# A change to a kernel

A Trainium2 kernel in Tile. Each change is traced through the code before it is run; then its result is given, and at the end why.

## The inputs

From the reference program:

~~~python
D_MODEL = 1024
BATCH = 1
SEQ = 512
DEPTH = 1
CTX_LEN = 256
GRID_W = 64
N_HEADS = 8
HEAD_DIM = 64
D_ATT = N_HEADS * HEAD_DIM
WIN_ROWS_MAX = 8
WIN_COLS = 16
D_CONV = 512
CONV_WIDTH = 31
N_GROUPS = 4
EXPERTS_PER_GROUP = 8
N_EXPERTS = N_GROUPS * EXPERTS_PER_GROUP
TOP_K_IN_GROUP = 2
D_EXPERT = 512
MOE_BLOCK = 128
NORM_EPS = 1e-6
NEG_INF = -1e30
Q0 = 0
K0 = Q0 + D_ATT
V0 = K0 + D_ATT
GLU0 = V0 + D_ATT
GA0 = GLU0 + 2 * D_CONV
GB0 = GA0 + D_MODEL
D_IN = GB0 + D_MODEL
CHUNK = 64
Q_BLOCK = 2 * CHUNK
N_FOX_HEADS = 8
N_SB_HEADS = 8
FOX_WIDTH = N_FOX_HEADS * HEAD_DIM
SB_WIDTH = N_SB_HEADS * HEAD_DIM
MIX_WIDTH = FOX_WIDTH + SB_WIDTH
IN_COLS = 3 * FOX_WIDTH + N_FOX_HEADS + 3 * SB_WIDTH
PEER_HEADS = 8
PEER_N_KEYS = 128
PEER_N_EXPERTS = PEER_N_KEYS * PEER_N_KEYS
PEER_TOPK = 16
PEER_D_KEY = 256
PEER_HALF = PEER_D_KEY // 2
PEER_TOKEN_BLOCK = 128
N_MOD = 6
EPS = 1e-6
_drawn_inputs = setup_inputs
def setup_inputs(seed=0):
    out = dict(first_inputs(seed))
    for name, value in second_inputs(seed + 1).items():
        if name != "x":
            out[name + "_2"] = value
    return out
def setup_inputs(seed=0):
    import zlib
    import numpy as np
    out = dict(_drawn_inputs(seed))
    spreads = {}
    factors = {'b_mod': 3.417,
     'norm_mix': 6.575,
     'rpb': 8.0,
     'conv_b': 7.935,
     'conv_ln_g': 7.16,
     'conv_ln_b': 8.0,
     'norm_ffn': 3.116,
     'b_router_group': 6.872,
     'b_router_expert': 8.0}
    for name, (base, spread) in spreads.items():
        noise = np.random.default_rng([zlib.crc32(name.encode()), seed]).standard_normal(out[name].shape)
        drawn = base * np.exp(spread * noise) if base else spread * noise
        out[name] = __import__('jax').numpy.asarray(drawn.astype(out[name].dtype))
    for name, factor in factors.items():
        out[name] = (out[name] * factor).astype(out[name].dtype)
    return out
~~~

## The kernel

This version passes the check below. Parts that the changes do not touch are left out, as marked.

~~~python
import itertools
from contextlib import ExitStack
import numpy as np
import concourse.bass as bass
import concourse.tile as tile
from concourse import mybir
from concourse.bass import ds
F32 = mybir.dt.float32
F32R = mybir.dt.float32r
BF = mybir.dt.bfloat16
I32 = mybir.dt.int32
U32 = mybir.dt.uint32
# ... lines 13 to 16 left out
T = 512
D = 1024
KD = 8
# ... lines 20 to 65 left out
class Loader:
# ... lines 67 to 77 left out
    def add(self, key, ap, pools=("A",)):
        self.units.append((key, ap, pools))
    def pump(self):
        while self.next < len(self.units):
            key, ap, allowed = self.units[self.next]
# ... lines 83 to 93 left out
            self.live[key] = e
            self.next += 1
    def has(self, key):
        return key in self.live
    def get(self, key):
        return self.live[key][0]
    def free(self, key):
        self.live.pop(key)[1] = False
        for _, _, fifo in self.pools.values():
# ... lines 103 to 105 left out
class Splitter:
# ... lines 107 to 112 left out
    def add_cols(self, key, k, parts, only=None):
        n = UNIT // k // parts
        for i in range(parts) if only is None else (only,):
            self.todo.append((key, k, 0, k, i * n, (i + 1) * n, i == parts - 1))
    def add_rows(self, key, k, parts, only=None):
        n = k // parts
        for i in range(parts) if only is None else (only,):
            self.todo.append((key, k, i * n, (i + 1) * n, 0, UNIT // k, i == parts - 1))
# ... lines 121 to 126 left out
    def pump(self, limit):
        while self.todo and len(self.ready) < limit:
            if self.todo[0] is None:
                return
            key, k, k0, k1, lo, hi, last = self.todo[0]
            if self.pool is None or not self.ld.has(key):
                return
            self.todo.pop(0)
            v = self.ld.get(key).rearrange("p (k n) -> p k n", k=k)[:, k0:k1, lo:hi]
            H = self.pool.tile([128, k1 - k0, hi - lo], F32R, name="wH", tag="wH", bufs=self.ahead + 1)
            L = self.pool.tile([128, k1 - k0, hi - lo], F32R, name="wL", tag="wL", bufs=self.ahead + 1)
            self.kern.split(H, L, v, self.low)
            if last:
                self.ld.free(key)
            self.ready.append((key, H, L))
    def get(self, key, pump=True):
        self.pump(1)
        k, H, L = self.ready.pop(0)
        assert k == key, (k, key)
# ... lines 146 to 148 left out
class Fill:
    def __init__(self, gens, total):
        self.g = itertools.chain.from_iterable(gens)
        self.left = total
        self.credit = 0.0
    def run(self, us):
        self.credit += us
        while self.credit > 0:
            c = next(self.g, None)
            if c is None:
                self.left = 0.0
                self.credit = 0.0
                return
            self.credit -= c
            self.left -= c
    def finish(self):
        self.run(1e9)
class Kern:
# ... lines 167 to 189 left out
    def split(self, H, L, x, low="v"):
        self.nc.scalar.copy(H, x)
        (self.nc.vector if low == "v" else self.nc.gpsimd).tensor_tensor(out=L, in0=x, in1=H, op=OP.subtract)
    def mm3(self, ps, a, b, start, stop, skip=False):
        te = self.nc.tensor
        te.matmul(ps, a[0], b[0], start=start, stop=False, skip_group_check=skip)
        te.matmul(ps, a[0], b[1], start=False, stop=False, skip_group_check=skip)
        te.matmul(ps, a[1], b[0], start=False, stop=stop, skip_group_check=skip)
# ... lines 198 to 213 left out
    def rms(self, ps_pool, sm, x, n):
        nc = self.nc
        ss = ps_pool.tile([128, n], F32, name="ss", tag="st", bufs=1)
        for k in range(KD):
            sq = sm.tile([128, n * 128], F32, name="sq", tag="sq", bufs=2)
            nc.scalar.activation(sq, x[:, k], AF.Square)
            for j in range(n):
                nc.tensor.matmul(ss[:, j:j + 1], sq[:, j * 128:(j + 1) * 128], self.c("ones")[:, 0:1],
# ... lines 222 to 224 left out
    def modulated(self, sm, x, bc, n, a, sh, H, L, hf=None):
# ... lines 226 to 232 left out
        for k in range(KD):
            t = sm.tile([128, n * 128], F32, name="mt", tag="sq", bufs=2)
# ... lines 235 to 275 left out
    def plan(self):
# ... lines 277 to 282 left out
        if "b1" in on:
# ... lines 284 to 290 left out
            for u in range(6, 10):
                ld.add(("in", u), ap["w_in"][u])
                sp.add_cols(("in", u), 8, 2)
                for _ in range(4):
# ... lines 295 to 343 left out
        if "peer" in on:
            seen = set()
            for s in self.peer_plan():
# ... lines 347 to 350 left out
                key = ({"q": "wq", "d": "d", "u": "u"}[s[0]], i)
                if key not in seen:
                    seen.add(key)
                    ld.add(key, ap[{"q": "w_q", "d": "t_dn", "u": "t_up"}[s[0]]][i])
                if s[0] == "q":
                    sp.add_cols(key, 8, 2, half)
                else:
                    sp.add_rows(key, 16 if s[0] == "d" else 2, 2, half)
# ... lines 359 to 366 left out
    def mod_unit(self, which, u, ps, sm):
# ... lines 368 to 377 left out
        sb = sm.tile([128, 256], F32, name="modsb", tag="modsb", bufs=2)
        nc.scalar.copy(sb, pt[:, :256])
        self.mod_pend = (which, u, sb)
    def mod_flush(self, ps, pt=None):
# ... lines 382 to 384 left out
        which, u, sb = self.mod_pend
# ... lines 386 to 389 left out
        for h in range(2):
            nc.tensor.matmul(pm[:, h, :], sb[:, h * 128:(h + 1) * 128], self.c("msel"), start=True, stop=True)
# ... lines 392 to 397 left out
                                    in1=self.p("b_ada")[:, 2 * u:2 * u + 2], op=OP.add)
    def mul_cols(self, out, g, sc):
        self.nc.vector.scalar_tensor_tensor(out, sc, 1.0, g, op0=OP.add, op1=OP.mult)
    def debug_start(self):
        nc = self.nc
        with ExitStack() as es:
            ps = es.enter_context(self.tc.tile_pool(name="psd", bufs=1, space=PSUM))
            sm = es.enter_context(self.tc.tile_pool(name="smd", bufs=1))
            self.mod_start(sm)
            for u in range(24):
                self.mod_unit("m1", u, ps, sm)
            for u in range(24):
                self.mod_unit("m2", u, ps, sm)
            self.mod_flush(ps)
        self.xT = self.xp.tile([128, KD, T], F32, name="xT", tag="xT")
        nc.scalar.dma_start(out=self.xT, in_=self.ap["x_dbg"])
    def do_b1(self):
        nc, tc, ap = self.nc, self.tc, self.ap
        with ExitStack() as es:
            hp = es.enter_context(tc.tile_pool(name="h", bufs=1))
            sm = es.enter_context(tc.tile_pool(name="sm", bufs=1))
            self.mod_start(sm)
            wp = es.enter_context(tc.tile_pool(name="w", bufs=1))
            self.sp.use(wp)
            ap_ = es.enter_context(tc.tile_pool(name="att", bufs=1))
            hH = hp.tile([128, KD, T], F32R, name="hH", tag="hH")
            hL = hp.tile([128, KD, T], F32R, name="hL", tag="hL")
            x = self.xp.tile([128, KD, T], F32, name="xT", tag="xT")
            for k in range(2):
                nc.scalar.dma_start(out=x[:, 4 * k:4 * k + 4], in_=ap["x"][:, 4 * k:4 * k + 4])
            with ExitStack() as qs:
                qkv = qs.enter_context(tc.tile_pool(name="qkv", bufs=1))
                qT = qkv.tile([128, 4, T], F32, name="qT")
                kT = qkv.tile([128, 4, T + CTX], F32, name="kT")
                v = qkv.tile([128, 6, 512], F32, name="v")
                with tc.tile_pool(name="hc", bufs=1) as hcp, tc.tile_pool(name="ps1", bufs=1, space=PSUM) as ps:
                    cx = ap_.tile([128, KD, CTX], F32, name="cx", tag="u")
                    nc.scalar.dma_start(out=cx, in_=ap["ctx"])
                    hcH = ap_.tile([128, KD, CTX], F32R, name="hcH", tag="attH")
                    hcL = ap_.tile([128, KD, CTX], F32R, name="hcL", tag="attL")
                    bc = self.rms(ps, sm, x, 4)
                    rb = hcp.tile([128, T], F32, name="rb")
                    nc.scalar.copy(rb, bc)
                    bc = self.rms(ps, sm, cx, 2)
                    rbc = hcp.tile([128, CTX], F32, name="rbc")
                    nc.scalar.copy(rbc, bc)
                    for u in range(8):
                        self.mod_unit("m1", u, ps, sm)
                    self.mod_flush(ps)
                    self.mul_cols(self.amul, self.p("norm_mix"), self.mod1[:, 8:16, 0])
                    self.mul_cols(self.amulc, self.p("norm_mix"), self.mod1[:, 8:16, 1])
                    self.modulated(sm, x, rb, 4, self.amul, self.mod1[:, 0:8, 0], hH, hL)
                    for m in range(8):
                        if m == 2:
                            self.modulated(sm, cx, rbc, 2, self.amulc, self.mod1[:, 0:8, 1], hcH, hcL)
                        H, L = self.sp.get(("in", m // 2))
                        pt = ps.tile([128, T], F32, name="pt", tag="mm", bufs=2)
                        for k in range(KD):
                            self.mm3(pt, (H[:, k], L[:, k]), (hH[:, k], hL[:, k]), k == 0, k == KD - 1)
                        if m < 4:
                            nc.scalar.mul(qT[:, m], pt, 0.125)
                        else:
                            pc = ps.tile([128, CTX], F32, name="pc", tag="mod", bufs=1)
                            for k in range(KD):
                                self.mm3(pc, (H[:, k], L[:, k]), (hcH[:, k], hcL[:, k]), k == 0, k == KD - 1)
                            nc.scalar.copy(kT[:, m - 4, :T], pt)
                            nc.scalar.copy(kT[:, m - 4, T:], pc)
                    for _ in self.value_steps(("in", 4), ps, (hH, hL), v, (hcH, hcL), "mm"):
                        pass
                u_t = ap_.tile([128, 4, T + 30], F32, name="u", tag="u")
                attH = ap_.tile([128, 4, T], F32R, name="attH", tag="attH")
                attL = ap_.tile([128, 4, T], F32R, name="attL", tag="attL")
# ... lines 470 to 482 stand in the diff
                    for k in range(8):
                        H, L = w[k // 4]
                        self.mm3(pv[:, j - j0], (s[0][:, k, o:o + 128], s[1][:, k, o:o + 128]),
                                 (H[:, k % 4], L[:, k % 4]), k == 0 and j == j0, k == 7, skip=True)
                        if k % 2:
                            yield 0.66
                self.evac(v[:, j0:j0 + 2, u * 256:(u + 1) * 256], pv)
    def dmaj_steps(self, key, h, ps, out, kn=8, tag="fl", pump=True):
        H, L = self.sp.get(key, pump)
        pt = ps.tile([128, T], F32, name="pt", tag=tag, bufs=2)
        for k in range(kn):
            self.mm3(pt, (H[:, k], L[:, k]), (h[0][:, k], h[1][:, k]), k == 0, k == kn - 1)
            yield 0.66
        out(pt)
    def dmaj(self, key, h, ps, kn=8):
        H, L = self.sp.get(key)
        pt = ps.tile([128, T], F32, name="pt", tag="mm", bufs=2)
        for k in range(kn):
            self.mm3(pt, (H[:, k], L[:, k]), (h[0][:, k], h[1][:, k]), k == 0, k == kn - 1)
        return pt
    def attention1(self, hH, hL, qT, kT, v, u_t, attH, attL, wp, sm):
        nc, tc, ap = self.nc, self.tc, self.ap
        with tc.tile_pool(name="a1", bufs=1) as a1, tc.tile_pool(name="ps2", bufs=1, space=PSUM) as ps:
            def glu(m):
                pt = self.dmaj(("in", 6 + m // 2), (hH, hL), ps)
                if m < 4:
                    nc.scalar.copy(u_t[:, m, 15:15 + T], pt)
                else:
                    sg = sm.tile([128, T], F32, name="sg", tag="sq", bufs=2)
                    nc.scalar.activation(sg, pt, AF.Sigmoid)
                    nc.vector.tensor_tensor(out=u_t[:, m - 4, 15:15 + T], in0=u_t[:, m - 4, 15:15 + T],
                                            in1=sg, op=OP.mult)
            fill = []
            m = 8
            for g in range(8):
                fill.append(lambda g=g: glu(g))
                for _ in range(2):
                    fill.append(lambda m=m: self.mod_unit("m1", m, ps, sm))
                    m += 1
            for m in range(8):
                fill.append(lambda m=m: self.mod_unit("m2", m, ps, sm))
            bias = self.xp.tile([128, 4, 14, 64], F32, name="bias", tag="xT")
            def load_bias(h):
                nc.gpsimd.dma_start(out=bias[:, h % 4], in_=ap["rpbx"][h])
                nc.gpsimd.tensor_tensor(out=bias[:, h % 4], in0=bias[:, h % 4],
                                        in1=self.c("band").unsqueeze(1).to_broadcast([128, 14, 64]), op=OP.add)
            def scores(hp, i):
                loc = [ps.tile([128, T], F32, name=f"loc{s}", tag=f"loc{s}") for s in range(2)]
                cxs = [ps.tile([128, CTX], F32, name=f"cxs{s}", tag=f"cxs{s}") for s in range(2)]
                q = [qT[64 * s:64 * s + 64, hp, i * 128:(i + 1) * 128] for s in range(2)]
                for s in range(2):
                    nc.tensor.matmul(loc[s], q[s], kT[64 * s:64 * s + 64, hp, :T], start=True, stop=True)
                for s in range(2):
                    nc.tensor.matmul(cxs[s], q[s], kT[64 * s:64 * s + 64, hp, T:], start=True, stop=True)
                off = 6 - 2 * i
                res = []
                m1 = a1.tile([128, 8], F32, name="m1", tag="m1", bufs=2)
                for s in range(2):
                    nc.vector.tensor_reduce(out=m1[:, 2 + s:3 + s], in_=cxs[s], axis=AX.X, op=OP.max)
                    P = a1.tile([128, T + CTX], F32, name="P", tag="P", bufs=4)
                    nc.vector.tensor_tensor_reduce(
                        out=P[:, :T], in0=loc[s],
                        in1=bias[:, (2 * hp + s) % 4].rearrange("p b c -> p (b c)")[:, off * 64:(off + 8) * 64],
                        scale=1.0, scalar=-3e38, op0=OP.add, op1=OP.max, accum_out=m1[:, s:s + 1])
                    nc.vector.tensor_scalar(m1[:, 4 + s:5 + s], m1[:, s:s + 1], m1[:, 2 + s:3 + s], -1.0,
                                            op0=OP.max, op1=OP.mult)
                    s1 = a1.tile([128, 4], F32, name="s1", tag="s1", bufs=4)
                    nc.scalar.activation(P[:, T:], cxs[s], AF.Exp, bias=m1[:, 4 + s:5 + s], accum_out=s1[:, 1:2])
                    nc.scalar.activation(P[:, :T], P[:, :T], AF.Exp, bias=m1[:, 4 + s:5 + s], accum_out=s1[:, 0:1])
                    res.append((P, s1))
                return res
# ... lines 554 to 569 left out
            def pv(hp, i, PTs):
                if i == 0:
                    pvs[hp] = ps.tile([128, T], F32, name="pv", tag="pv")
# ... lines 573 to 585 left out
            nf = len(fill)
            done = 0
            pend = None
            for n, (hp, i) in enumerate(steps):
# ... lines 590 to 595 left out
                while done < mid:
                    fill[done]()
                    done += 1
                PTs = turn(hp, i, Ps)
                while done < goal:
                    fill[done]()
                    done += 1
                pv(hp, i, PTs)
    def merge(self, hp, hH, hL, u_t, attH, attL, ap_, wp, sm):
        nc, tc, ap = self.nc, self.tc, self.ap
        with tc.tile_pool(name="mg", bufs=1) as mg, tc.tile_pool(name="ps3", bufs=1, space=PSUM) as ps:
# ... lines 607 to 623 left out
            def step(n):
                for _ in range(n):
                    next(conv, None)
            m2 = 8
            h = (hH, hL)
# ... lines 629 to 645 left out
            for _ in conv:
                pass
# ... lines 648 to 667 left out
            for k in range(4):
# ... lines 669 to 671 left out
                self.split(yH[:, k], yL[:, k], y[:, k])
            zH = hp.tile([128, KD, T], F32R, name="zH", tag="hH")
            zL = hp.tile([128, KD, T], F32R, name="zL", tag="hL")
            for m in range(8):
# ... lines 676 to 678 left out
                self.split(zH[:, m], zL[:, m], gB[:, m])
# ... lines 680 to 684 left out
    def do_moe(self):
        nc, tc, ap, ld = self.nc, self.tc, self.ap, self.ld
        x = self.xT
        with ExitStack() as es:
            mp = es.enter_context(tc.tile_pool(name="moe", bufs=1))
            hH = mp.tile([128, 4, D], F32R, name="htH")
            hL = mp.tile([128, 4, D], F32R, name="htL")
# ... lines 692 to 698 left out
            with tc.tile_pool(name="rt", bufs=1) as rp, tc.tile_pool(name="psr", bufs=1, space=PSUM) as ps:
# ... lines 700 to 703 left out
                for j in range(4):
                    for c in range(2):
# ... lines 706 to 709 left out
                        self.split(hH[:, j, o], hL[:, j, o], t1.rearrange("p a b -> p (a b)"))
            with ExitStack() as e2:
# ... lines 712 to 716 left out
                for quad in range(8):
                    xg = self.dispatch(wk, ps, hH, hL, lambda j, k: slot[:, k, j, quad:quad + 1], 256)
# ... lines 719 to 727 left out
            self.overflow(mp, hH, hL, over, orow, grow, blk)
# ... lines 729 to 833 left out
    def dispatch(self, wk, ps, hH, hL, slot, n):
# ... lines 835 to 842 left out
        for k0 in range(0, KD, g):
            pt = ps.tile([128, g, n], F32, name="pd", tag="pd", bufs=2)
            for k in range(k0, k0 + g):
                for j in range(4):
                    for i, h in enumerate((hH, hL)):
# ... lines 848 to 916 left out
    def overflow(self, mp, hH, hL, over, orow, grow, blk):
# ... lines 918 to 920 left out
        with tc.tile_pool(name="ov", bufs=1) as wk, tc.tile_pool(name="pso", bufs=1, space=PSUM) as ps:
            with tc.For_i(0, nov, 1) as i:
# ... lines 923 to 930 left out
                wd = [load("w_ed", u).rearrange("p (k n) -> p k n", k=2) for u in range(2)]
                xg = self.dispatch(wk, ps, hH, hL, lambda j, k: over[:, k, j:j + 1], CAP)
                PT = wk.tile([128, 1, T], F32R, name="PT", tag="PT")
                gs = self.turned(wk, PT[:, 0], orow, grow, self.c("pcol")[:, 0:1], CAP)
                gu = []
                for w in (wg, wu):
                    pt = ps.tile([128, 512], F32, name="gu", tag="gu", bufs=2)
                    gu.append(pt)
                    for k in range(KD):
                        nc.tensor.matmul(pt[:CAP], xg[:, k], w[k // 4][:, k % 4], start=k == 0, stop=k == KD - 1)
                a = self.swiglu(wk, gu[0], gu[1], CAP)
                tp = ps.tile([128, 4, CAP], F32, name="tp", tag="pd", bufs=2)
                for f in range(4):
                    nc.tensor.transpose(tp[:, f], a[:CAP, f * 128:(f + 1) * 128], self.c("ident")[:CAP, :CAP])
                aT = wk.tile([128, 4, CAP], F32, name="aT", tag="aT")
                nc.vector.tensor_copy(aT, tp)
                Y = [ps.tile([128, 512], F32, name=f"Y{h}", tag=f"Y{h}") for h in range(2)]
                for f in range(4):
                    for h in range(2):
                        nc.tensor.matmul(Y[h][:CAP], aT[:, f], wd[f // 2][:, f % 2, h * 512:(h + 1) * 512],
                                         start=f == 0, stop=f == 3)
                yH = wk.tile([128, 1, D], F32R, name="yH")
                yL = wk.tile([128, 1, D], F32R, name="yL")
                self.y_parts(Y, CAP, gs, yH[:, 0], yL[:, 0])
                self.combine(ps, yH, yL, PT, 1, CAP)
                nc.vector.tensor_scalar(over, over, -float(CAP), None, op0=OP.add)
                nc.vector.tensor_scalar(orow, orow, -float(CAP), None, op0=OP.add)
    def rstd_ln(self, r, ss, scale, bias):
        self.nc.scalar.activation(r, ss, AF.Ln, scale=scale, bias=bias)
        self.nc.scalar.activation(r, r, AF.Exp, scale=-0.5)
    def norm_twice(self, ps, sm):
        nc, x = self.nc, self.xT
        V = nc.vector
        g = self.p("final_norm")
        og = sm.tile([128, KD, 2], F32, name="og")
        V.memset(og, 1.0)
        V.tensor_tensor(out=og[:, :, 1], in0=g, in1=g, op=OP.mult)
        ss = ps.tile([128, 4, 2], F32, name="ss", tag="st", bufs=1)
        for k in range(KD):
            sq = sm.tile([128, T], F32, name="sq", tag="sq", bufs=2)
            if k % 2:
                V.tensor_tensor(out=sq, in0=x[:, k], in1=x[:, k], op=OP.mult)
            else:
                nc.scalar.activation(sq, x[:, k], AF.Square)
            for j in range(4):
                nc.tensor.matmul(ss[:, j], sq[:, j * 128:(j + 1) * 128], og[:, k],
                                 start=(k == 0 and j == 0), stop=(k == KD - 1 and j == 3), skip_group_check=True)
        r1, r2, t = [sm.tile([128, 4], F32, name=n) for n in ("r1", "r2", "rt")]
        self.rstd_ln(r1, ss[:, :, 0], 1.0 / D, self.eps)
        V.tensor_tensor(out=t, in0=r1, in1=r1, op=OP.mult)
        V.tensor_tensor(out=t, in0=ss[:, :, 1], in1=t, op=OP.mult)
        self.rstd_ln(r2, t, 1.0 / D, self.eps)
        V.tensor_tensor(out=r2, in0=r1, in1=r2, op=OP.mult)
        both = ps.tile([128, T], F32, name="both", tag="bc", bufs=2)
        self.row_bcast(both, r2, 4)
        first = ps.tile([128, T], F32, name="first", tag="bc", bufs=2)
        self.row_bcast(first, r1, 4)
        return first, both
    def do_att2(self):
        nc, tc = self.nc, self.tc
        x = self.xT
        V = nc.vector
        nc.scalar.preload_act_table_set("natural_log_exp_and_others")
        self.mul_cols(self.amul, self.p("g_mix2"), self.mod2[:, 8:16])
        V.tensor_tensor(out=self.amul, in0=self.amul, in1=self.p("final_norm"), op=OP.mult)
        with ExitStack() as es:
            hp = es.enter_context(tc.tile_pool(name="h2", bufs=1))
            sm = es.enter_context(tc.tile_pool(name="sm2", bufs=1))
            self.sp.ahead = 2
            self.sp.use(es.enter_context(tc.tile_pool(name="w2", bufs=1)))
            qkv = es.enter_context(tc.tile_pool(name="qkv2", bufs=1))
# ... lines 1002 to 1011 stand in the diff
                    first, both = self.norm_twice(ps, sm)
                    self.modulated(sm, x, both, 4, self.amul, self.mod2[:, 0:8], hH, hL)
                    wait = [lambda k=k: V.scalar_tensor_tensor(x[:, k], x[:, k], self.p("final_norm")[:, k:k + 1],
                                                               first, op0=OP.mult, op1=OP.mult) for k in range(KD)]
                    decay = self.decays(ps, sm, h, Fb)
                    for m in range(8):
                        def out(pt):
                            if m < 4:
                                nc.scalar.mul(fq[:, m], pt, 0.125)
                            else:
                                nc.scalar.copy(fk[:, m - 4], pt)
                        if m == 0:
                            for _ in itertools.zip_longest(*(
                                    self.dmaj_steps(("in2", 0), h, ps,
                                                    lambda pt, m=m: nc.scalar.mul(fq[:, m], pt, 0.125), pump=m == 0)
                                    for m in range(2))):
                                pass
                        elif m > 1:
                            for _ in self.dmaj_steps(("in2", m // 2), h, ps, out):
                                pass
                        next(decay, None)
                        wait.pop(0)()
                    for _ in self.value_steps(("in2", 4), ps, h, fv):
                        next(decay, None)
# ... lines 1036 to 1048 stand in the diff
                    nc.vector.scalar_tensor_tensor(x[:, m], pt, self.mod2[:, 16 + m:17 + m], x[:, m],
                                                   op0=OP.mult, op1=OP.add)
        self.sp.ahead = 1
        self.sp.pool = None
    def decays(self, ps, sm, h, Fb):
        nc = self.nc
        V = nc.vector
        wf = self.p("w_f").rearrange("p (k n) -> p k n", k=8)
        wH = sm.tile([128, 8, 8], F32R, name="wfH")
        wL = sm.tile([128, 8, 8], F32R, name="wfL")
        self.split(wH, wL, wf)
        yield
        lf = ps.tile([128, 4, 8], F32, name="lf", tag="st", bufs=1)
        for j in range(4):
            o = slice(j * 128, (j + 1) * 128)
            for k in range(KD):
                self.mm3(lf[:, j], (h[0][:, k, o], h[1][:, k, o]), (wH[:, k], wL[:, k]), k == 0, k == KD - 1)
        z, e, logf = [sm.tile([128, 4, 8], F32, name=n) for n in ("fz", "fe", "logf")]
        V.tensor_tensor(out=z, in0=lf, in1=self.p("b_fg").unsqueeze(1).to_broadcast([128, 4, 8]), op=OP.add)
        V.scalar_tensor_tensor(e, z, -1.0, z, op0=OP.mult, op1=OP.min)
        nc.scalar.activation(e, e, AF.Exp)
        nc.scalar.activation(e, e, AF.Ln, bias=1.0)
        V.scalar_tensor_tensor(logf, z, 0.0, e, op0=OP.min, op1=OP.subtract)
        yield
        p = ps.tile([128, T], F32, name="fc", tag="st", bufs=1)
        for j in range(4):
            nc.tensor.matmul(p[:8, j * 128:], logf[:, j], self.c("triones")[:, :T - j * 128], start=j == 0, stop=j == 3,
                             skip_group_check=True)
        F = sm.tile([8, T], F32, name="F")
        nc.scalar.mul(F, p[:8], -1.0)
        yield
        for hd in range(8):
            p = ps.tile([128, T], F32, name="fb", tag="bc", bufs=2)
            nc.tensor.matmul(p, self.c("ident")[:8, hd:hd + 1].to_broadcast([8, 128]), F, start=True, stop=True)
            V.tensor_copy(Fb[:, hd], p)
            yield
    def head_norm(self, ps, sm, pv, fo, g, out, ssum=None):
        nc = self.nc
        V = nc.vector
        sq = sm.tile([128, T], F32, name="sq", tag="sq", bufs=2)
        nc.scalar.activation(sq, pv, AF.Square)
        V.tensor_copy(fo, pv)
        yield
        st = ps.tile([128, T], F32, name="st", tag="st", bufs=1)
        for j in range(4):
            nc.tensor.matmul(st[:, 2 * j:2 * j + 2], sq[:, j * 128:(j + 1) * 128], self.c("hsel"),
                             start=True, stop=True)
        r = sm.tile([128, 8], F32, name="rstd", tag="rstd", bufs=2)
        if ssum is None:
            self.rstd_ln(r, st[:, :8], 1.0 / 64, self.eps)
        else:
            V.scalar_tensor_tensor(r, ssum, EPS, ssum, op0=OP.mult, op1=OP.mult)
            V.scalar_tensor_tensor(r, st[:, :8], 1.0 / 64, r, op0=OP.mult, op1=OP.add)
            self.rstd_ln(r, r, 1.0, 0.0)
        yield
# ... lines 1104 to 1110 stand in the diff
        V.tensor_copy(negu, self.c("negu"))
        def proj(m):
# ... lines 1113 to 1119 stand in the diff
            S = [ps.tile([128, T], F32, name=f"S{s}", tag=f"S{s}") for s in range(2)]
            for s in range(2):
                nc.tensor.matmul(S[s][:, i * 128:n], self.idb, negu, start=True, stop=False, skip_group_check=True)
            for s in range(2):
                nc.tensor.matmul(S[s][:, :n], fq[64 * s:64 * s + 64, hp, i * 128:n], fk[64 * s:64 * s + 64, hp, :n],
                                 start=False, stop=True, skip_group_check=True)
            res = []
            for s in range(2):
                P = fx.tile([128, T], F32, name="P", tag="P", bufs=2)
                m = fx.tile([128, 1], F32, name="m", tag="m", bufs=4)
                V.tensor_tensor_reduce(out=P[:, :n], in0=S[s][:, :n], in1=Fb[:, 2 * hp + s, :n], scale=-1.0,
                                       scalar=3e38, op0=OP.add, op1=OP.min, accum_out=m)
                nc.scalar.activation(P[:, :n], P[:, :n], AF.Exp, bias=m, scale=-1.0, accum_out=ssum[:, hp, i, s:s + 1])
                res.append(P)
            return res
        def turn(hp, i, Ps):
            PTs = []
            for P in Ps:
                t1 = ps.tile([128, 4, 128], F32, name="t1", tag="tr", bufs=2)
                for c in range(i + 1):
                    nc.tensor.transpose(t1[:, c], P[:, c * 128:(c + 1) * 128], self.c("ident"))
                PT = fx.tile([128, 4, 128], F32, name="PT", tag="PT", bufs=3)
                PTs.append(PT)
                self.evac(PT[:, :i + 1], t1[:, :i + 1])
            return PTs
        pvs = {}
        def pv(hp, i, PTs):
            if i == 0:
                pvs[hp] = ps.tile([128, T], F32, name="pv", tag="pv")
            p = pvs[hp]
            for c in range(i + 1):
                for s in range(2):
                    hd = 2 * hp + s
                    nc.tensor.matmul(p[64 * s:64 * s + 64, i * 128:(i + 1) * 128], fv[:, c, hd * 64:(hd + 1) * 64],
                                     PTs[s][:, c], start=c == 0, stop=c == i, skip_group_check=True)
        norm = iter(())
        pend = None
        for n, (hp, i) in enumerate((hp, i) for hp in range(4) for i in range(4)):
            Ps = scores(hp, i)
            if pend:
                pv(*pend)
                if pend[1] == 3:
                    q = pend[0]
                    norm = self.head_norm(ps, sm, pvs[q], fq[:, q], self.p("g_fox"), fq[:, q],
                                          ssum[:, q].rearrange("p i s -> p (i s)"))
                    next(norm)
            fill.run(fill.left / (16 - n))
            next(norm, None)
            pend = (hp, i, turn(hp, i, Ps))
        fill.finish()
        pv(*pend)
# ... lines 1171 to 1177 stand in the diff
        V.tensor_copy(ltri, self.c("ltri"))
        nones = sb.tile([128, 128], F32R, name="nones")
        V.tensor_scalar(nones, self.c("ones"), -1.0, None, op0=OP.mult)
        negl = sb.tile([128, 128], BF, name="negl")
        V.tensor_copy(negl, self.c("negl"))
        units = {0: ((1, 0, 1, 128), (0, 128, 0, 256)), 2: [(j, j * 128, 2, 128) for j in range(3)],
                 3: [(j, j * 128, 3, 128) for j in range(4)]}
        width = {0: 384, 2: 384, 3: 512}
        diag = {0: (0, 128), 2: (256,), 3: (384,)}
        later = {0: ((0, 256, 1),), 2: ((256, 0, 2), (128, 0, 1)), 3: ((384, 0, 3), (256, 0, 2), (128, 0, 1))}
        Z, X, A = {}, {}, {}
        def scores(u):
            hp, b = u
            n = width[b]
            z = Z[u] = ps.tile([128, 2, 512], F32, name="z", tag="z", bufs=3)
            for j, o, qb, w in units[b]:
                for s in range(2):
                    r = slice(64 * s, 64 * s + 64)
                    nc.tensor.matmul(z[:, s, o:o + w], k[r, hp, j * 128:(j + 1) * 128], q[r, hp, qb * 128:qb * 128 + w],
                                     start=o == 0, stop=False, skip_group_check=True)
            for s in range(2):
                for o in diag[b]:
                    nc.tensor.matmul(z[:, s, o:o + 128], self.idb, negl, start=False, stop=True, skip_group_check=True)
            sp = sb.tile([128, 2, 512], F32, name="sp", tag="sp", bufs=4)
            H = sb.tile([128, 2, 512], F32R, name="H", tag="H", bufs=3)
            L = sb.tile([128, 2, 512], F32R, name="L", tag="L", bufs=3)
            zn, spn, Hn, Ln = z[:, :, :n], sp[:, :, :n], H[:, :, :n], L[:, :, :n]
            V.tensor_scalar(spn, zn, 80.0, None, op0=OP.min)
            nc.scalar.activation(spn, spn, AF.Exp)
            nc.scalar.activation(spn, spn, AF.Ln, bias=1.0)
            V.tensor_tensor(out=spn, in0=zn, in1=spn, op=OP.max)
            V.tensor_copy(Hn, spn)
            V.tensor_tensor(out=Ln, in0=spn, in1=Hn, op=OP.subtract)
            X[u] = (H, L, sp)
        def rest(u):
            z = Z.pop(u)
            n = width[u[1]]
            H, L, a = X.pop(u)
            for s in range(2):
                for x in (H, L):
                    nc.tensor.matmul(z[:, s, :n], ltri, x[:, s, :n], start=False, stop=False, skip_group_check=True)
                    for i, o, m in later[u[1]]:
                        nc.tensor.matmul(z[:, s, o:o + 128 * m].rearrange("p (m q) -> p m q", m=m), nones,
                                         x[:, s, i:i + 128].unsqueeze(1).to_broadcast([128, m, 128]), start=False,
                                         stop=x is L and m == 1, skip_group_check=True)
            nc.scalar.activation(a[:, :, :n], z[:, :, :n], AF.Exp)
            A[u] = a
        pvs = {}
        def pv(u):
            hp, b = u
            a = A.pop(u)
            if b == 0:
                pvs[hp] = ps.tile([128, T], F32, name="pv", tag="pv")
            for n, (j, o, qb, w) in enumerate(reversed(units[b])):
                for s in range(2):
                    hd = 2 * hp + s
                    nc.tensor.matmul(pvs[hp][64 * s:64 * s + 64, qb * 128:qb * 128 + w], v[:, j, hd * 64:(hd + 1) * 64],
                                     a[:, s, o:o + w], start=n == 0, stop=n == len(units[b]) - 1,
                                     skip_group_check=True)
        def norm(hp):
            fo = sb.tile([128, T], F32, name="fo", tag="fo")
            for _ in self.head_norm(ps, sm, pvs[hp], fo, self.p("g_sb"), fo):
                yield
            self.split(mH[:, 4 + hp], mL[:, 4 + hp], fo)
        seq = [(hp, b) for hp in range(4) for b in (0, 2, 3)]
# ... lines 1243 to 1249 stand in the diff
                rest(seq[n])
            next(nrm, None)
            if n > 0:
                u = seq[n - 1]
                if u[1] == 0:
                    for _ in nrm:
                        pass
                pv(u)
                if u[1] == 3:
                    nrm = norm(u[0])
# ... lines 1260 to 1265 stand in the diff
        for m in range(16):
            seq.append(("q", m))
            if m >= 2:
                for _ in range({14: 4, 15: 14}.get(m, 2)):
                    seq.append(("d", c))
                    c += 1
        seq.append(("mark",))
        while c < SPILL:
            seq.append(("d", c))
            c += 1
        seq.append(("mark",))
        seq.append(("d", SPILL))
        for c in range(SPILL, 128):
            if c < 127:
                seq.append(("d", c + 1))
            seq.append(("u", c))
        for c in range(SPILL):
            seq.append(("u", c))
        return seq
    def do_peer(self):
        nc, tc, ap = self.nc, self.tc, self.ap
        x = self.xT
        V = nc.vector
        ND = 384
        JG = 3
        seq = self.peer_plan()
        self.mul_cols(self.amul, self.p("g_ffn2"), self.mod2[:, 32:40])
        with ExitStack() as es:
            dp = es.enter_context(tc.tile_pool(name="pd", bufs=1, space=bass.MemoryType.DRAM))
            xs = dp.tile([128, KD, T], F32, name="xs")
            gd = dp.tile([3, 128, 128, 128], F32, name="gd")
            sd = dp.tile([SPILL, 128, ND], F32, name="sd")
            pp = es.enter_context(tc.tile_pool(name="pp", bufs=1))
            hH = pp.tile([128, KD, T], F32R, name="hH")
            hL = pp.tile([128, KD, T], F32R, name="hL")
            ht = pp.tile([128, D], F32, name="ht")
            idx = pp.tile([128, 128], I32, name="idx")
            gate = pp.tile([128, 128], F32, name="gate")
            S = pp.tile([128, 128], F32, name="S")
            cl = [pp.tile([128, ND], F32, name=n) for n in ("c1", "c2", "cg")]
            def score_steps(c, ps, pool, out):
                H, L = self.sp.get(("d", c // 2))
                pt = ps.tile([128, ND], F32, name="pS", tag="pS", bufs=2)
                for k in range(KD):
                    self.mm3(pt, (H[:, k], L[:, k]), (hH[:, k, :ND], hL[:, k, :ND]), k == 0, k == KD - 1)
                    if k < KD - 1:
                        yield
                g = pool.tile([128, ND], F32, name="gS", tag="gS", bufs=3)
                nc.scalar.activation(g, pt, AF.Gelu)
                out(g)
                yield
            def score(c, ps, pool):
                r = []
                for _ in score_steps(c, ps, pool, r.append):
                    pass
                return r[0]
            def spill_steps(c, ps, pool):
                return score_steps(c, ps, pool, lambda g: nc.sync.dma_start(out=sd[c], in_=g))
            def spill(c, ps, pool):
                for _ in spill_steps(c, ps, pool):
                    pass
            with ExitStack() as e2:
                rt = e2.enter_context(tc.tile_pool(name="rt2", bufs=1))
                i1, i2, gt = [rt.tile([128, 4, 128], F32, name=n) for n in ("i1", "i2", "gt")]
                with ExitStack() as e3:
                    sm = e3.enter_context(tc.tile_pool(name="sm3", bufs=1))
                    self.sp.use(e3.enter_context(tc.tile_pool(name="w3", bufs=1)))
                    ps = e3.enter_context(tc.tile_pool(name="ps8", bufs=1, space=PSUM))
                    sk = sm.tile([128, 16, 128], F32, name="skeys")
                    nc.scalar.dma_start(out=sk, in_=ap["skeys"].rearrange("p (m n) -> p m n", m=16))
                    hf = sm.tile([128, KD, T], F32, name="hf")
                    bc = self.rms(ps, sm, x, 4)
                    self.modulated(sm, x, bc, 4, self.amul, self.mod2[:, 24:32], hH, hL, hf)
# ... lines 1339 to 1347 left out
                    while True:
# ... lines 1349 to 1358 left out
                        pt = self.dmaj(("wq", m // 2), (hH, hL), ps)
# ... lines 1360 to 1362 left out
                        for j in range(4):
                            nc.tensor.matmul(s4[:, j], q[:, j * 128:(j + 1) * 128], sk[:, m], start=True, stop=True)
# ... lines 1365 to 1380 left out
            with ExitStack() as e3:
# ... lines 1382 to 1425 left out
                for _ in steps:
                    pass
            with ExitStack() as e3:
# ... lines 1429 to 1448 left out
                def prep(n):
# ... lines 1450 to 1457 left out
                    self.split(AH, AL, A)
                    return AH, AL
                nxt = prep(0)
                for n, c in enumerate(order):
# ... lines 1462 to 1464 left out
                    H, L = self.sp.get(("u", c // 2))
# ... lines 1466 to 1475 left out
                for _ in G:
                    pass
# ... lines 1478 to 1489 left out
        with tc.tile_pool(name="f2", bufs=1) as sm, tc.tile_pool(name="psg", bufs=1, space=PSUM) as ps:
# ... lines 1491 to 1717 left out
~~~

## The check

Each version is built for the chip and then run in the instruction-level simulator with its race detector on. The run must end, and the outputs must be finite and agree with the reference within bounds. A version can fail by a data race, a semaphore race, a deadlock, NaN or inf, wrong values, a read of memory that it has not written, or a refusal by the build. The simulator fills memory that was never written with NaN and refuses most reads of bytes that still belong to an earlier tile. Tile gives a tile its slot at its first write; tiles of one tag take their slots in the order in which the code first writes them, while other ready work may be reordered; a deadlock over slots is found when the kernel is built.

## Change 1, to the kernel above

~~~diff
--- before.py
+++ after.py
@@ -470,13 +470,14 @@
                 nc.gpsimd.memset(u_t, 0.0)
                 self.attention1(hH, hL, qT, kT, v, u_t, attH, attL, wp, sm)
             self.merge(hp, hH, hL, u_t, attH, attL, ap_, wp, sm)
-    def value_steps(self, key, ps, h, v, hc=None, tag="fl"):
+    def value_steps(self, key, ps, h, v, hc=None, tag="fl", bufs=2, banks=1):
         n = 6 if hc is not None else 4
         for u in range(2):
             k0 = (key[0], key[1] + u)
             w = [self.sp.get(k0), self.sp.get(k0, pump=False)]
             for j0 in range(0, n, 2):
-                pv = ps.tile([128, 2, 256], F32, name="pvv", tag=tag, bufs=2)
+                pv = ps.tile([128, banks * 512], F32, name="pvv", tag=tag, bufs=bufs)
+                pv = pv[:, :512].rearrange("p (j n) -> p j n", j=2)
                 for j in range(j0, j0 + 2):
                     s = h if j < 4 else hc
                     o = (j % 4) * 128
@@ -1002,10 +1003,10 @@
             hH = hp.tile([128, KD, T], F32R, name="hH", tag="hH")
             hL = hp.tile([128, KD, T], F32R, name="hL", tag="hL")
             h = (hH, hL)
-            sq, sk, sv = [qkv.tile([128, 4, T], F32, name=n) for n in ("sq", "sk", "sv")]
+            sq, sk, sv, fq = [qkv.tile([128, 4, T], F32, name=n) for n in ("sq", "sk", "sv", "fq")]
             with ExitStack() as e2:
                 fx = e2.enter_context(tc.tile_pool(name="fx", bufs=1))
-                fq, fk, fv = [fx.tile([128, 4, T], F32, name=n) for n in ("fq", "fk", "fv")]
+                fk, fv = [fx.tile([128, 4, T], F32, name=n) for n in ("fk", "fv")]
                 Fb = fx.tile([128, 8, T], F32, name="Fb")
                 with tc.tile_pool(name="ps4", bufs=1, space=PSUM) as ps:
                     self.sp.pump(3)
@@ -1036,13 +1037,9 @@
                     for _ in decay:
                         pass
                 with tc.tile_pool(name="ps5", bufs=1, space=PSUM) as ps:
-                    self.fox(fx, ps, sm, h, fq, fk, fv, Fb, sq, sk, sv)
-                mH = hp.tile([128, KD, T], F32R, name="mH", tag="hH")
-                mL = hp.tile([128, KD, T], F32R, name="mL", tag="hL")
-                for m in range(4):
-                    self.split(mH[:, m], mL[:, m], fq[:, m])
+                    self.fox(fx, ps, sm, h, fq, fk, fv, Fb, sq, sk)
             with tc.tile_pool(name="sb", bufs=1) as sb, tc.tile_pool(name="ps6", bufs=1, space=PSUM) as ps:
-                self.stick(sb, ps, sm, sq, sk, sv, mH, mL)
+                mH, mL = self.stick(hp, sb, ps, sm, h, sq, sk, sv, fq)
             with tc.tile_pool(name="ps7", bufs=1, space=PSUM) as ps:
                 for m in range(8):
                     pt = self.dmaj(("out2", m // 2), (mH, mL), ps)
@@ -1104,7 +1101,7 @@
         self.row_bcast(st, r, 4, 2)
         V.scalar_tensor_tensor(out, fo, g, st, op0=OP.mult, op1=OP.mult)
         yield
-    def fox(self, fx, ps, sm, h, fq, fk, fv, Fb, sq, sk, sv):
+    def fox(self, fx, ps, sm, h, fq, fk, fv, Fb, sq, sk):
         nc = self.nc
         V = nc.vector
         negu = fx.tile([128, 128], BF, name="negu")
@@ -1113,7 +1110,7 @@
             if m < 4:
                 return self.dmaj_steps(("in2", 6 + m // 2), h, ps, lambda pt: nc.scalar.mul(sq[:, m], pt, 0.125))
             return self.dmaj_steps(("in2", 6 + m // 2), h, ps, lambda pt: nc.scalar.copy(sk[:, m - 4], pt))
-        fill = Fill([proj(m) for m in range(8)] + [self.value_steps(("in2", 10), ps, h, sv)], 12 * 8 * 0.66)
+        fill = Fill([proj(m) for m in range(8)], 8 * 8 * 0.66)
         ssum = fx.tile([128, 4, 4, 2], F32, name="ssum")
         def scores(hp, i):
             n = 128 * (i + 1)
@@ -1171,7 +1168,7 @@
         for _ in self.head_norm(ps, sm, pvs[3], fq[:, 3], self.p("g_fox"), fq[:, 3],
                                 ssum[:, 3].rearrange("p i s -> p (i s)")):
             pass
-    def stick(self, sb, ps, sm, q, k, v, mH, mL):
+    def stick(self, hp, sb, ps, sm, h, q, k, v, fox):
         nc = self.nc
         V = nc.vector
         ltri = sb.tile([128, 128], F32R, name="ltri")
@@ -1243,7 +1240,13 @@
         nrm = iter(())
         scores(seq[0])
         scores(seq[1])
+        for _ in self.value_steps(("in2", 10), ps, h, v, None, "z", 3, 2):
+            pass
+        mH = hp.tile([128, KD, T], F32R, name="mH", tag="hH")
+        mL = hp.tile([128, KD, T], F32R, name="mL", tag="hL")
         for n in range(13):
+            if 4 <= n < 8:
+                self.split(mH[:, n - 4], mL[:, n - 4], fox[:, n - 4])
             if n + 2 < 12:
                 scores(seq[n + 2])
             if n < 12:
@@ -1260,6 +1263,7 @@
                     next(nrm)
         for _ in nrm:
             pass
+        return mH, mL
     def peer_plan(self):
         seq = []
         c = 0
~~~

### Trace

1. The diff, hunk by hunk.
 - `value_steps` gains `bufs` and `banks`. Its PSUM tile becomes `[128, banks * 512]` with a `[128, 2, 256]` view of the first 512 columns.
 - `do_att2` moves `fq` from pool `fx` to pool `qkv`.
 - After `fox`, the creation of `mH`/`mL` and four splits are removed. `stick` gets `hp`, `h` and `fq`, and returns `mH, mL`.
 - `fox` drops `sv`. Its `Fill` loses the `("in2", 10)` values, and its total goes from 96 to 64 steps of 0.66.
 - `stick` runs the value projection after two `scores` calls, on tag `"z"`, three slots of two banks. It then makes `mH`/`mL` and splits `fox` columns at trips 4 to 7.

2. Does the default form of `value_steps` change? With `banks=1` the tile is `[128, 512]` F32, 2048 bytes, the same bank as `[128, 2, 256]`. `pv[:, :512].rearrange("p (j n) -> p j n", j=2)` gives n = 256, so `pv[:, j - j0]` is 256 columns as before. The call with `"mm"` in `do_b1` and the `("in2", 4)` call with `"fl"` therefore keep their slot size and count. Nothing differs there.

3. PSUM in `ps6`. `z` is `[128, 2, 512]` F32, 4096 bytes, bufs=3: 6 banks. `pv` takes one and `st` one, which makes 8. The new pvv tile is `[128, 1024]` F32, also 4096 bytes, with the same tag and bufs=3. The total stays at 8 banks.

4. Accumulation in the new place. For each pvv tile, `start` is `k == 0 and j == j0`, so only the first product of the first column half has it. The Trainium skill's PSUM page says that such a matmul clears the bits of the whole 2 KiB bank for the quadrants written, and that a later matmul without it overwrites where the bit is clear. Half j0+1 lies in columns 256 to 511 of that same bank, so its first product overwrites and the rest add. The second bank of the slot is neither written nor read through pvv. The next `z` in that slot starts each `z[:, s]` with `start=o == 0`; for b = 0 the first unit has o = 0, and for b = 2 and 3 the j = 0 unit comes first, so stale bits are cleared.

5. Can the slots of `"z"` lock up? `scores(seq[0])` and `scores(seq[1])` hold two. The four pvv tiles (u = 0, 1; j0 = 0, 2) come next. pvv 1 takes the third slot and is freed by its `evac`; pvv 2, 3 and 4 can follow through it. Suppose instead that pvv 2 had to take z0's slot. Then it would wait for `rest(seq[0])`, whose matmuls are written later on the same TensorE, and with the written order kept by `tc.manual_schedule()` it would lock up; the third slot, freed by each `evac`, spares it that. The same goes for z1 and `rest(seq[1])`. The `scores(seq[2])` tile follows pvv 4. Each of these tiles waits only for work written before it, so there is no cycle.

6. Weight stream. `fox` takes `in2` 6 to 9 through `proj(0..7)`, and `fill.finish()` drains the chain. `value_steps` then gets 10 and 11, the same order as before. `self.sp.ahead = 2` gives three wH and three wL slots in `w2`, which stays open until the `with` on `es` ends. The middle lines of `get` are left out. With two held by one `u`, the next halves wait only for products of the preceding `u`, or of `proj(7)`, all earlier in the code. The later `out2` halves likewise wait on products already written, and no `self.sp.use` intervenes in the printed lines.

7. Who writes `sv` before it is read? The `evac` writes `v[:, j0:j0+2, u*256:(u+1)*256]` for j0 = 0, 2 and u = 0, 1: all four blocks and 512 columns. The first reader is `pv(seq[0])` at n = 1, after the loop over `value_steps`. With `hc=None`, n is 4, so the `hc` arm is never taken. Of the projections `scores` reads only `q` and `k`, which `proj` finished. Every byte is written under this name first.

8. Lifetime of `hH`/`hL`. `mH` has tag `"hH"` in a bufs=1 pool, so its first write waits for the release of `hH`. The last readers are the pvv matmuls, written before `mH`. First write: `self.split(mH[:, 0], ...)` at n = 4, or a `norm` split. Could `norm(0)` write `mH` before it exists? `nrm = norm(u[0])` first happens at n = 3, since seq[2] = (0, 3), and `mH` is bound before the loop. At n = 4, u = (1, 0) exhausts it. The closure reads the variable at that time. Closed.

9. Names. The parameter `hp` is shadowed in `scores`, `pv` and `norm` by their own locals, and `seq = [(hp, b) for hp in range(4) ...]` keeps its `hp` in the comprehension. `hp.tile` after it is still the pool. `h`, `v` and `fox` are not rebound in `stick`'s printed lines. Lines 1171 to 1177 show only constants' start and the signature.

10. Coverage of `mH`. Trips 4, 5, 6, 7 write columns 0 to 3 from `fox[:, n - 4]`. `norm(0..3)` writes 4 to 7, the last drained by `for _ in nrm` before the return. `out2` reads k = 0 to 7. `fq` is normalised in place by `head_norm`, with index 3 done at the end of `fox`. Since `fq` is now in `qkv`, closing `fx` leaves it alive.

11. SBUF growth. `fx` with `fq` outside: 16384 + 16384 + 256 + 128 + 4096 + 128 + 6144 = 43520 bytes, with 8192 for `fq` 51712, as before. In `sb`: 16384 + 12288 + 12288 + 2048 + 512 + 512 + 256 = 44288, plus 8192 is 52480. The peak of this block rises by 768 bytes. The sizes of constants and loader pools are left out, so a total cannot be formed.

12. Engines of the new accesses: the splits read SBUF `fq` and write SBUF through ScalarE and VectorE. The matmuls read SBUF and write PSUM, one bank each. All are legal by the engine tables.

13. Weighing. The riskiest new access is pvv borrowing `"z"` slots while two scores are live; equal 4096-byte tiles and a third slot that each `evac` frees close it. The second is `mH` over `hH`, closed by its creation after the last `h` reader. What remains open is 768 bytes of SBUF. The forecast is a pass.

Verdict before the run: it passes the check (chance of passing: 85 in 100).

### Result

The version passed the check.

## Why change 1 passed

A near version read memory that it had not written, or went out of bounds:

~~~text
RuntimeError: Attempt to read data for psum tensor pvv_9143 (id: 573) accessed memory that's potentially conflicting with
  - pt_8987 (line 492, 
~~~

From that version to this one:

~~~diff
--- before.py
+++ after.py
@@ -471,5 +471,5 @@
                 self.attention1(hH, hL, qT, kT, v, u_t, attH, attL, wp, sm)
             self.merge(hp, hH, hL, u_t, attH, attL, ap_, wp, sm)
-    def value_steps(self, key, ps, h, v, hc=None, tag="fl", bufs=2, wide=256):
+    def value_steps(self, key, ps, h, v, hc=None, tag="fl", bufs=2, banks=1):
         n = 6 if hc is not None else 4
         for u in range(2):
@@ -477,5 +477,6 @@
             w = [self.sp.get(k0), self.sp.get(k0, pump=False)]
             for j0 in range(0, n, 2):
-                pv = ps.tile([128, 2, wide], F32, name="pvv", tag=tag, bufs=bufs)[:, :, :256]
+                pv = ps.tile([128, banks * 512], F32, name="pvv", tag=tag, bufs=bufs)
+                pv = pv[:, :512].rearrange("p (j n) -> p j n", j=2)
                 for j in range(j0, j0 + 2):
                     s = h if j < 4 else hc
@@ -1240,5 +1241,5 @@
         scores(seq[0])
         scores(seq[1])
-        for _ in self.value_steps(("in2", 10), ps, h, v, None, "z", 3, 512):
+        for _ in self.value_steps(("in2", 10), ps, h, v, None, "z", 3, 2):
             pass
         mH = hp.tile([128, KD, T], F32R, name="mH", tag="hH")
~~~

The risky place is the accumulation start in `value_steps`: `k == 0 and j == j0` gives `start` only to the first matmul of the first half. The Trainium skill's PSUM page says such a matmul clears the written-bits of its own 2 KiB bank only, and that a matmul without it adds where a bit is set. So both halves must share one bank.

The passing version keeps that: `pv[:, :512].rearrange("p (j n) -> p j n", j=2)` puts half 0 in columns 0 to 255 and half 1 in 256 to 511 of the slot's first bank (512 F32, 2048 bytes), though the tile is `banks * 512` = 1024 wide to match `z`.

The near version used `[128, 2, wide]` with `wide` 512 and `[:, :, :256]`. Half 1 then began 2048 bytes on, in the second bank, where no matmul of `pvv` had `start`. Its first product would add to leftover contents where the bits were still set. The message fits: reading `pvv_9143` met memory of `pt_8987`, an earlier tile, likely the `pt` of `dmaj_steps` in the closed pool `ps5`; the read is likely the accumulating matmul, since the printed part of the message names no instruction. The simulator refuses that; on a chip, by the same page, it would likely give wrong sums without an error (not run).

The trace in hindsight. The forecast was right. Step 4 decided it: half j0+1 "lies in columns 256 to 511 of that same bank", which is the fact the near version breaks.

Step 9 is false in a detail: lines 1171 to 1177 "show only constants' start and the signature". They also hold the closing `head_norm` loop of `fox`.

Step 13 put the slot borrowing first as "riskiest"; the near run shows that bank placement was the sharper edge.

Step 5 assumed how slots are handed out, step 6 rested on the unprinted lines 146 to 148 of `get`, and step 11 lacked a total. Step 6 calls those the "middle lines" of `get`; they are its last lines, after the `assert`. The pass settles, for the build and simulator, the slot cycle, the weight order and the 768 bytes, whose sums (51712 and 52480) recount correctly.

To carry over. When a PSUM tile is widened to fit a larger shared slot, check that every region accumulated without its own `start` stays in the 2 KiB bank that the one `start` matmul clears.
